# A change to a kernel

A Trainium2 kernel in raw Bass for eight cores. Each change is traced through the code before it is run; then its result is given, and at the end why.

## The inputs

From the reference program:

~~~python
D_MODEL = 1024
BATCH = 16
SEQ = 2048
DEPTH = 4
N_MIXERS = 3
D_FF = 4 * D_MODEL
N_GROUPS = 4
GROUP_DIM = D_MODEL // N_GROUPS
POOL_WINDOWS = (2, 4, 8, 16)
CONV_WIDTH = 31
CONV_PAD = CONV_WIDTH // 2
D_CONV = D_MODEL
NORM_EPS = 1e-6
LN_EPS = 1e-5
RES_SCALE = (2 * DEPTH) ** -0.5
kernel_name = 'hybrid_pool_conv_fourier_encoder'
def setup_inputs(seed: int = 0) -> dict:
    key = jax.random.key(seed)
    keys = iter(jax.random.split(key, 64))
    f32 = jnp.float32
    def dense(shape, fan_in, scale=1.0):
        return jax.random.normal(next(keys), shape, f32) * (scale * fan_in ** -0.5)
    def gain(n):
        return 1.0 + 0.02 * jax.random.normal(next(keys), (n,), f32)
    def bias(n):
        return 0.02 * jax.random.normal(next(keys), (n,), f32)
    inp = {'x': jax.random.normal(next(keys), (BATCH, SEQ, D_MODEL), f32)}
    def mlp_params(i):
        inp[f'l{i}_norm_mlp'] = gain(D_MODEL)
        inp[f'l{i}_mlp_up'] = dense((D_MODEL, D_FF), D_MODEL)
        inp[f'l{i}_mlp_down'] = dense((D_FF, D_MODEL), D_FF, RES_SCALE)
    def pool_params(i):
        inp[f'l{i}_norm_mix'] = gain(D_MODEL)
        inp[f'l{i}_pool_w_in'] = dense((D_MODEL, D_MODEL), D_MODEL)
        inp[f'l{i}_pool_w_group'] = dense((N_GROUPS, GROUP_DIM, GROUP_DIM), GROUP_DIM)
        inp[f'l{i}_pool_scale'] = gain(D_MODEL)
        inp[f'l{i}_pool_w_out'] = dense((D_MODEL, D_MODEL), D_MODEL, RES_SCALE)
        mlp_params(i)
    def conv_params(i):
        inp[f'l{i}_norm_mix'] = gain(D_MODEL)
        inp[f'l{i}_conv_w_in'] = dense((D_MODEL, 2 * D_CONV), D_MODEL)
        inp[f'l{i}_conv_dw'] = dense((CONV_WIDTH, D_CONV), CONV_WIDTH)
        inp[f'l{i}_conv_dw_bias'] = bias(D_CONV)
        inp[f'l{i}_conv_ln_g'] = gain(D_CONV)
        inp[f'l{i}_conv_ln_b'] = bias(D_CONV)
        inp[f'l{i}_conv_w_out'] = dense((D_CONV, D_MODEL), D_CONV, RES_SCALE)
        mlp_params(i)
    def fourier_params(i):
        inp[f'l{i}_norm_mix'] = gain(D_MODEL)
        inp[f'l{i}_fourier_w_in'] = dense((D_MODEL, D_MODEL), D_MODEL)
        inp[f'l{i}_fourier_w_out'] = dense((D_MODEL, D_MODEL), D_MODEL, RES_SCALE)
        mlp_params(i)
    pool_params(0)
    conv_params(1)
    fourier_params(2)
    pool_params(3)
    inp['final_norm'] = gain(D_MODEL)
    return inp
~~~

## The kernel

This version passes the check below. Parts that the changes do not touch are left out, as marked.

~~~python
import math
import contextlib
import numpy as np
import ml_dtypes
import concourse.bass as bass
import concourse.mybir as mybir
from concourse.bass_utils import run_bass_kernel_spmd
F32 = mybir.dt.float32
BF16 = mybir.dt.bfloat16
AF = mybir.ActivationFunctionType
ALU = mybir.AluOpType
POOL_WINDOWS = (2, 4, 8, 16)
KINDS = ("pool", "conv", "four", "pool")
# ... lines 14 to 18 left out
TT = 512
S = 2048
D = 1024
FF = 4096
DC = D // 128
NT = S // TT
DG = 256
GC = 2
TC = S // 128
# ... lines 28 to 38 stand in the diff
        nonlocal off
        lay[name] = off
        off += n
    for li, kind in enumerate(KINDS):
# ... lines 43 to 55 left out
def weight_shapes():
    out = {}
    for li, kind in enumerate(KINDS):
        if kind == "pool":
            out[f"l{li}_pool_w_in"] = (D, D)
            out[f"l{li}_pool_w_group"] = (4, DG, DG)
            out[f"l{li}_pool_w_out"] = (D, D)
        elif kind == "conv":
# ... lines 64 to 72 stand in the diff
def al(x, a=256):
    return (x + a - 1) // a * a
def tile(j):
    return slice(j * TT, (j + 1) * TT)
class Rot:
    def __init__(self, items):
        self.items = list(items)
        self.i = 0
    def next(self):
        v = self.items[self.i % len(self.items)]
        self.i += 1
        return v
class Kit:
# ... lines 86 to 93 left out
    def tick(self, sem, *keys, by=1):
        self.total[sem] += by
        for key in keys:
            self.value[key] = (sem, self.total[sem])
        return self.sem[sem], by
    def at(self, *key):
        sem, n = self.known.get(key, ("const", 1))
        return self.sem[sem], n
    def bank(self, *key):
        return self.ps[:, self.known.get(("bank",) + key, 0), :]
    def take(self, kind, b, key):
        before = self.holder.get((kind, b))
# ... lines 106 to 125 left out
    def vcol(self, name, c=0, n=1):
        o = self.vlay[name] + c
        return self.VEC[:, o:o + n]
    def lay_out(self):
# ... lines 130 to 136 stand in the diff
        self.VEC = v(so, F32, (nv,)); so += nv * 4
        cm = v(so, BF16, (256,)); so += 512
        self.CM = cm
# ... lines 140 to 146 stand in the diff
        self.H_OFF = H
        self.H = v(H, BF16, (DC, S))
        F = 98304
        self.FLEX = F
# ... lines 151 to 156 stand in the diff
        to = F + 2 * FCS * TT * 2
        self.TR = [v(to + i * TT * 4, F32, (TT,)) for i in range(3)]
        L = S + 16
# ... lines 160 to 162 left out
        for _i in range(2):
# ... lines 164 to 167 left out
        for _i in range(2):
# ... lines 169 to 177 left out
        ln = o
        self.DIAG = []
        for _i in range(2):
            self.DIAG.append(v(o, BF16, (CONV_W, 128))); o = al(o + CONV_W * 128 * 2)
        self.SG = [v(o + i * TT * 4, F32, (TT,)) for i in range(2)]; o += 2 * TT * 4
        assert o <= self.W_OFF
        LT = [v(ln + i * TT * 4, F32, (TT,)) for i in range(10)]; ln += 10 * TT * 4
# ... lines 185 to 205 stand in the diff
    number = {}
    for s in range(nseq):
        for li, kind in enumerate(KINDS):
# ... lines 209 to 220 left out
def pe_group(k, e, key, b):
    before = k.take("bank", b, key)
    if before is not None:
        e.wait_ge(*k.at("free", *before))
    return k.ps[:, b, :]
def pe_stats(k, e, n, j, late):
    bank = pe_group(k, e, ("st", n, j), k.rot_s.next())
    for c in range(DC):
        e.wait_ge(*k.at("sq", n, j, c))
        ins = e.matmul(bank, k.ONES, k.SQT[:, c, :] if late else k.H[:, c, tile(j)],
                       start=c == 0, stop=c == DC - 1)
    ins.then_inc(*k.tick("grp", ("st", n, j)))
def pe_h(k, e, n, j, c):
    e.wait_ge(*k.at("h", n, j, c))
def pe_project(k, e, s, li, j, src, rhs):
    w = k.slab(k.num["wout", s, li], DC, D)
    if j == 0:
        e.wait_ge(*k.at("w", k.num["wout", s, li]))
    for oc in range(DC):
        key = ("po", s, li, j, oc)
        bank = pe_group(k, e, key, k.rot_a.next())
        for kc in range(DC):
            if oc == 0:
                e.wait_ge(*k.at(src, s, li, j, kc))
            ins = e.matmul(bank, w[:, kc, oc * 128:(oc + 1) * 128], rhs(kc), start=kc == 0, stop=kc == DC - 1)
        ins.then_inc(*k.tick("grp", key, ("wdone", k.num["wout", s, li])))
def pe_pool(k, e, s, li):
    n = (s, 2 * li)
    def u_tile(ci, j):
        g, oc = divmod(ci, GC)
        num = k.num["pin", s, li, g]
        w = k.slab(num, DC, DG)
        e.wait_ge(*k.at("w", num))
        key = ("pa", s, li, ci, j)
        bank = pe_group(k, e, key, k.rot_a.next())
        for kc in range(DC):
            if ci < 2:
                pe_h(k, e, n, j, kc)
            ins = e.matmul(bank, w[:, kc, oc * 128:(oc + 1) * 128], k.H[:, kc, tile(j)],
                           start=kc == 0, stop=kc == DC - 1)
        ins.then_inc(*k.tick("grp", key))
    def group_out(g):
        w = k.slab(k.num["pin", s, li, g], GC, DG, off=DC * DG * 2)
        for oc in range(GC):
# ... lines 265 to 289 left out
def pe_conv(k, e, s, li):
    n = (s, 2 * li)
    def glu(c, tiles):
        num = k.num["cin", s, li, c]
        wv, wg = k.slab(num, DC, 128), k.slab(num, DC, 128, off=DC * 128 * 2)
        e.wait_ge(*k.at("w", num))
        for j in tiles:
# ... lines 297 to 306 left out
            ins.then_inc(*k.tick("grp", kg, ("wdone", num)))
    ln_banks = {}
    def ln_sums(j, c):
# ... lines 310 to 315 left out
        ins = e.matmul(b1, k.ONES, k.SQ[pair], start=c == 0, stop=c == DC - 1)
        ins.then_inc(*k.tick("grp", ("ls1", s, li, j)))
        e.wait_ge(*k.at("ls", s, li, j, c))
        ins = e.matmul(b2, k.ONES, k.SQ[pair + 1], start=c == 0, stop=c == DC - 1)
        ins.then_inc(*k.tick("grp", ("lmq", s, li, ln_turn(j, c)), ("ls2", s, li, j)))
# ... lines 321 to 328 left out
    for c in range(DC):
        for j in range(NT):
# ... lines 331 to 335 left out
            for t in range(NPE):
                ins = e.matmul(bank, k.DIAG[c % 2][:, t, :], k.V[c][:, j * TT + t:j * TT + t + TT],
                               start=t == 0, stop=t == NPE - 1)
                if t == NPE - 1:
                    ins.then_inc(*k.tick("grp", key))
# ... lines 341 to 345 left out
    e.wait_ge(*k.at("w", k.num["wout", s, li]))
    for j in range(NT):
        for oc in range(DC):
            key = ("po", s, li, j, oc)
            bank = pe_group(k, e, key, k.rot_a.next())
            for kc in range(DC):
                if oc == 0:
                    e.wait_ge(*k.at("y", s, li, j, kc))
                ins = e.matmul(bank, w[:, kc, oc * 128:(oc + 1) * 128], k.SLB[j % 2][:, kc, :],
                               start=kc == 0, stop=kc == DC - 1)
            ins.then_inc(*k.tick("grp", key, ("wdone", k.num["wout", s, li])))
            if j + 2 < NT:
                ln_sums(j + 2, oc)
# ... lines 359 to 436 stand in the diff
    steps = [(b, j) for b in range(NSLAB) for j in range(NT)]
    def up(b, j):
        num = k.num["mlp", s, li, b]
# ... lines 440 to 446 stand in the diff
            bank = pe_group(k, e, key, k.rot_u.next())
            for kc in range(DC):
                if b == 0 and fc == 0:
# ... lines 450 to 452 left out
            ins.then_inc(*k.tick("grp", key))
    def down(i, b, j):
        w = k.slab(k.num["mlp", s, li, b], FCS, D, off=DC * SL * 2)
        for oc in range(DC):
# ... lines 457 to 463 left out
            ins.then_inc(*k.tick("grp", key, ("wdone", k.num["mlp", s, li, b])))
# ... lines 465 to 473 left out
def pe_end(k, e, s):
    more = s + 1 < k.nseq
    if more:
        pe_stats(k, e, (s + 1, 0), 1, False)
    pe_stats(k, e, (s, 8), NT - 1, False)
    if more:
# ... lines 480 to 485 stand in the diff
        pe_stats(k, e, (0, 0), j, False)
    for s in range(k.nseq):
        for li, kind in enumerate(KINDS):
# ... lines 489 to 496 left out
def act_squares(k, e, n, j):
    late = n[1] % 2 == 1
    for c in range(DC):
        e.wait_ge(*k.at("x", n, j, c))
        if late:
            g = k.vcol(f"l{n[1] // 2}_norm_mlp", c)
            e.activation(k.H[:, c, tile(j)], k.X[:, c, tile(j)], AF.Copy, scale=g).then_inc(*k.tick("hm", ("h", n, j, c)))
            if j:
                e.wait_ge(*k.at("st", n, j - 1))
            ins = e.activation(k.SQT[:, c, :], k.X[:, c, tile(j)], AF.Square)
        else:
            if n[1] == 8:
                e.wait_ge(*k.at("up", n[0], 3, NSLAB - 1, j, FCS - 1))
            elif n[1]:
                e.wait_ge(*k.at("up", n[0], n[1] // 2 - 1, NSLAB - 1, j, FCS - 1))
            elif n[0]:
                e.wait_ge(*k.at("st", (n[0] - 1, 8), j))
            ins = e.activation(k.H[:, c, tile(j)], k.X[:, c, tile(j)], AF.Square)
        ins.then_inc(*k.tick("sq", ("sq", n, j, c)))
def act_rms(k, e, n, j):
    if n[1] % 2:
        r = k.RT[j]
    else:
        i = k.rs_turn.next()
        before = k.take("rs", i, (n, j))
        if before is not None:
            e.wait_ge(*k.at("h", *before, DC - 1))
        r = k.RS[i]
    e.wait_ge(*k.at("st", n, j))
    e.activation(r, k.bank("st", n, j), AF.Ln, bias=k.vcol("eps", 0), scale=1.0 / D).then_inc(
        *k.tick("ln", ("free", "st", n, j), ("ln", n, j)))
    e.wait_ge(*k.at("ln", n, j))
    e.activation(r, r, AF.Exp, scale=-0.5).then_inc(*k.tick("r", ("r", n, j)))
def act_pool(k, e, s, li):
    n = (s, 2 * li)
    sc = f"l{li}_pool_scale"
    def u_tile(ci, j):
        if ci >= 2:
            e.wait_ge(*k.at("p", s, li, ci - 2))
        key = ("pa", s, li, ci, j)
        e.wait_ge(*k.at(*key))
        e.activation(k.UB[ci % 2][:, 8 + j * TT:8 + (j + 1) * TT], k.bank(*key), AF.Copy).then_inc(
            *k.tick("evict", ("free",) + key))
# ... lines 540 to 543 left out
        for oc in range(GC):
# ... lines 545 to 568 left out
def act_conv(k, e, s, li):
# ... lines 570 to 574 left out
        key = ("gg", s, li, c, j)
# ... lines 576 to 581 left out
    def ln_parts(j, c):
# ... lines 583 to 586 left out
        if c < DC - 1 or j >= 2:
            e.activation(k.SQ[2 * (q % 2)], k.C[:, c, tile(j)], AF.Copy).then_inc(*k.tick("part", ("lc", s, li, j, c)))
        e.activation(k.SQ[2 * (q % 2) + 1], k.C[:, c, tile(j)], AF.Square).then_inc(*k.tick("part", ("ls", s, li, j, c)))
    def rstd(j):
        e.wait_ge(*k.at("var", s, li, j))
        r = k.RSTD[j % 3]
        e.activation(r, r, AF.Ln, bias=k.vcol("eps", 1)).then_inc(*k.tick("ln", ("lnv", s, li, j)))
        e.wait_ge(*k.at("lnv", s, li, j))
        e.activation(r, r, AF.Exp, scale=-0.5).then_inc(*k.tick("r", ("rstd", s, li, j)))
    def swish(j):
        if j >= 2:
            e.wait_ge(*k.at("po", s, li, j - 2, DC - 1))
        for c in range(DC):
            e.wait_ge(*k.at("t1", s, li, j, c))
            e.activation(k.SLB[j % 2][:, c, :], k.T1[(j * DC + c) % 3], AF.Silu, bias=k.vcol(f"l{li}_conv_ln_b", c),
                         scale=k.vcol(f"l{li}_conv_ln_g", c)).then_inc(*k.tick("evict", ("y", s, li, j, c)))
# ... lines 603 to 625 left out
            swish(j + 1)
    for j in range(NT):
        if j:
# ... lines 629 to 677 stand in the diff
    first = (s + 1, 0)
    more = li == 3 and s + 1 < k.nseq
# ... lines 680 to 686 stand in the diff
        for fc in range(FCS):
            e.wait_ge(*k.at("t", s, li, b, j, fc))
            e.activation(k.A[i % 2][:, fc, :], k.TR[(i * FCS + fc) % 3], AF.Square).then_inc(
# ... lines 690 to 711 left out
def scalar_program(k, e):
    k.rs_turn = Rot([0, 1])
    e.wait_ge(*k.at("const"))
# ... lines 715 to 719 left out
        for li, kind in enumerate(KINDS):
# ... lines 721 to 727 left out
def dve_norm(k, e, n, j):
    g = "final_norm" if n[1] == 8 else f"l{n[1] // 2}_norm_mix"
    r = k.RS[k.which("rs", n, j)]
    e.wait_ge(*k.at("r", n, j))
    if n[1] == 8:
        if j >= 2:
            e.wait_ge(*k.at("out", n[0], j - 2))
        elif n[0]:
            e.wait_ge(*k.at("out", n[0] - 1, j + 2))
        o = k.O[j % 2]
        for c in range(DC):
            ins = e.scalar_tensor_tensor(o[:, c, :], k.X[:, c, tile(j)], k.vcol(g, c), r, ALU.mult, ALU.mult)
        ins.then_inc(*k.tick("h", ("h", n, j, DC - 1)))
        return
    for c in range(DC):
        e.scalar_tensor_tensor(k.H[:, c, tile(j)], k.X[:, c, tile(j)], k.vcol(g, c), r, ALU.mult, ALU.mult).then_inc(
            *k.tick("h", ("h", n, j, c)))
def dve_add(k, e, key, x):
    li, j, oc = key[2], key[-2], key[-1]
    e.wait_ge(*k.at(*key))
    xs = k.X[:, oc, tile(j)]
    e.tensor_tensor(xs, xs, k.bank(*key), ALU.add).then_inc(*k.tick("xadd", ("free",) + key, *x))
def dve_pool(k, e, s, li):
# ... lines 751 to 757 left out
    T, E1 = k.PT, k.E1
# ... lines 759 to 763 left out
        g, oc = divmod(ci, GC)
# ... lines 765 to 788 left out
        ins = e.tensor_tensor(P[:, oc, 0:half], E1[:, 0:half], U[:, 8:8 + half], ALU.subtract)
# ... lines 790 to 801 left out
        for oc in range(DC):
            dve_add(k, e, ("po", s, li, j, oc), [("x", m, j, oc)])
def dve_conv(k, e, s, li):
# ... lines 805 to 813 left out
        key = ("gv", s, li, c, j)
# ... lines 815 to 835 left out
    def normalize(j):
        mean, rs = k.MEAN[j % 3], k.RSTD[j % 3]
        for c in range(DC):
            q = j * DC + c
            t1 = k.T1[q % 3]
            if q >= 3:
                e.wait_ge(*k.at("y", s, li, (q - 3) // DC, (q - 3) % DC))
            e.tensor_tensor(t1, k.C[:, c, tile(j)], mean, ALU.subtract).then_inc(*k.tick("dve", ("t0", s, li, j, c)))
            if c == 0:
                e.wait_ge(*k.at("rstd", s, li, j))
            e.wait_ge(*k.at("t0", s, li, j, c))
            e.tensor_tensor(t1, t1, rs, ALU.mult).then_inc(*k.tick("dve", ("t1", s, li, j, c)))
# ... lines 848 to 858 left out
    for c in range(DC):
# ... lines 860 to 876 left out
        for j in range(NT):
# ... lines 878 to 880 left out
            e.scalar_tensor_tensor(cs, k.bank(*key), k.vcol(f"l{li}_conv_dw_bias", c), cs, ALU.add, ALU.add).then_inc(
                *k.tick("v", ("free",) + key, ("c", s, li, c, j)))
    for j in range(2):
# ... lines 884 to 886 left out
        e.tensor_copy(k.SQ[2 * (q % 2)], k.C[:, DC - 1, tile(j)]).then_inc(*k.tick("v", ("lc", s, li, j, DC - 1)))
        ln_math(j)
    normalize(0)
    for j in range(NT):
        for oc in range(DC):
            dve_add(k, e, ("po", s, li, j, oc), [("x", m, j, oc)])
        if j + 2 < NT:
            ln_math(j + 2)
# ... lines 895 to 929 stand in the diff
    more = li == 3 and s + 1 < k.nseq
    steps = [(b, j) for b in range(NSLAB) for j in range(NT)]
    def up(i):
# ... lines 933 to 935 left out
        for fc in range(FCS):
# ... lines 937 to 941 left out
            e.scalar_tensor_tensor(k.TR[q % 3], k.bank(*key), 0.0, k.RT[j], ALU.max, ALU.mult).then_inc(
# ... lines 943 to 947 left out
        for oc in range(DC):
# ... lines 949 to 959 left out
def vector_program(k, e):
    e.wait_ge(*k.at("const"))
# ... lines 962 to 964 left out
        for li, kind in enumerate(KINDS):
# ... lines 966 to 974 left out
def gpsimd_program(k, e):
    w = k.w
    def load(n, parts):
        if n >= 2:
            e.wait_ge(*k.at("wdone", n - 2))
        for off, dims, src in parts:
            e.dma_start(out=k.slab(n, *dims, off=off), in_=src).then_inc(*k.tick(f"w{n % 2}", ("w", n), by=16))
    for s in range(k.nseq):
        for li, kind in enumerate(KINDS):
            if kind == "pool":
                win, wg, wo = w[f"l{li}_pool_w_in"], w[f"l{li}_pool_w_group"], w[f"l{li}_pool_w_out"]
# ... lines 986 to 988 left out
            elif kind == "conv":
                win, wo = w[f"l{li}_conv_w_in"], w[f"l{li}_conv_w_out"]
                for c in range(DC):
                    load(k.num["cin", s, li, c], [
# ... lines 993 to 1023 stand in the diff
                *k.tick(f"out{j % 2}", ("out", s, j), by=16))
            if s + 1 < k.nseq:
                load_x(s + 1, j)
# ... lines 1027 to 1032 left out
def program(nseq, known):
    nc = bass.Bass("TRN2", target_bir_lowering=False, dynamic_dma_scratch_size=8192)
    k = Kit(nc, known, nseq)
    _lay, nv = vec_layout()
    k.xT = nc.dram_tensor("xT", [nseq, D, S], F32, kind="ExternalInput").ap()
# ... lines 1038 to 1044 stand in the diff
    k.num = plan(nseq)
    with contextlib.ExitStack() as es:
        es.enter_context(nc.allow_low_precision("bf16 matmul operands, fp32 accumulation"))
        k.arena = es.enter_context(nc.sbuf_tensor("arena", [128, ARENA // 4], F32))
        k.ps = es.enter_context(nc.psum_tensor("ps", [128, 8, TT], F32))
        k.lay_out()
        k.sem = {name: es.enter_context(nc.semaphore(f"s_{name}")) for name in SEMS}
# ... lines 1052 to 1063 left out
def pack_vecs(inputs):
    lay, nv = vec_layout()
# ... lines 1066 to 1084 left out
def const_tables():
    bf = ml_dtypes.bfloat16
    cmat = np.zeros((128, 256), np.float32)
    cmat[:, 0:128] = 1.0
    cmat[:, 128:256] = np.eye(128, dtype=np.float32)
    hk = DG // 2
    a = np.arange(DG, dtype=np.float64)
    ang = 2.0 * np.pi * np.outer(a, np.arange(hk, dtype=np.float64)) / DG
    csc = np.zeros((DG, NCOL), np.float64)
    csc[:, 0:hk] = np.cos(ang)
    csc[:, hk:2 * hk] = np.sin(ang)
# ... lines 1096 to 1122 stand in the diff
def kernel(**inputs):
    x = np.asarray(inputs["x"], np.float32)
    ncores = 8
# ... lines 1126 to 1133 left out
~~~

## The check

Each version is built for the chip and then run in the instruction-level simulator with its race detector on. The run must end, and the outputs must be finite and agree with the reference within bounds. A version can fail by a data race, a semaphore race, a deadlock, NaN or inf, wrong values, a read of memory that it has not written, or a refusal by the build. The simulator fills memory that was never written with NaN and refuses most reads of bytes that still belong to an earlier tile.

## Change 1, to the kernel above

~~~diff
--- before.py
+++ after.py
@@ -28,11 +28,11 @@
 SL = 512
 FCS = SL // 128
 NSLAB = FF // SL
-H2 = TC // 2
 NCOL = DG + 2
+HS = S // 2
 ARENA = 220160
-SEMS = ("const", "xin0", "xin1", "xin2", "xin3", "out0", "out1", "w0", "w1", "wx", "t0", "t1",
-        "grp", "sq", "hm", "ln", "r", "evict", "part", "h", "xadd", "v", "dve")
+SEMS = ("const", "xin0", "xin1", "xin2", "xin3", "out0", "out1", "w0", "w1", "wx", "tab",
+        "grp", "sq", "hm", "ln", "r", "evict", "part", "h", "xadd", "v", "dve", "fold", "gx")
 def vec_layout():
     lay, off = {}, 0
     def put(name, n):
@@ -64,9 +64,9 @@
             out[f"l{li}_conv_w_in"] = (D, 2 * D)
             out[f"l{li}_conv_w_out"] = (D, D)
         else:
-            out[f"l{li}_fourier_w_in"] = (D, D)
+            out[f"l{li}_fourier_w_in_t"] = (D, D)
             out[f"l{li}_fourier_w_out_perm"] = (D, D)
-            out[f"l{li}_fourier_w_out_x"] = (128, D)
+            out[f"l{li}_fourier_w_out_x"] = (4, D)
         out[f"l{li}_mlp_up"] = (D, FF)
         out[f"l{li}_mlp_down"] = (FF, D)
     return out
@@ -130,7 +130,7 @@
         lay, nv = vec_layout()
         self.vlay = lay
         v = self.view
-        small = nv * 4 + 512 + GC * NCOL * 2 + 4 * TT * 2 + 2 * TT * 4
+        small = nv * 4 + 512 + GC * NCOL * 2 + 4 * 2 + 520 * 2 + 4 * TT * 2 + 2 * TT * 4
         self.WSLOT = 16384
         so = (ARENA - small) // 256 * 256
         self.W_OFF = so - 2 * self.WSLOT
@@ -140,7 +140,11 @@
         self.ONES = cm[:, 0:128]
         self.IDENT = cm[:, 128:256]
         self.CSC = v(so, BF16, (GC, NCOL)); so += GC * NCOL * 2
-        self.SQ = [v(so + i * TT * 2, BF16, (TT,)) for i in range(4)]; so += 4 * TT * 2
+        self.CE = v(so, BF16, (4,)); so += 8
+        self.ALT = v(so, BF16, (520,)); so += 1040
+        self.SQ = [v(so + i * TT * 2, BF16, (TT,)) for i in range(4)]
+        self.W9 = v(so, BF16, (D,))
+        self.PN = v(so + 2 * D, BF16, (2, TT)); so += 4 * TT * 2
         self.RS = [v(so + i * TT * 4, F32, (TT,)) for i in range(2)]; so += 2 * TT * 4
         self.X = v(0, F32, (DC, S))
         H = 65536
@@ -151,6 +155,7 @@
         rt = F + 16384
         self.RT = [v(rt + i * TT * 4, F32, (TT,)) for i in range(NT)]
         self.SQT = v(rt + NT * TT * 4, BF16, (DC, TT))
+        self.SQH = v(rt + NT * TT * 4, BF16, (2, S))
         oo = rt + NT * TT * 4 + DC * TT * 2
         self.O = [v(oo + i * DC * TT * 4, F32, (DC, TT)) for i in range(2)]
         self.A = [v(F + i * FCS * TT * 2, BF16, (FCS, TT)) for i in range(2)]
@@ -185,21 +190,23 @@
         self.MEAN, self.RSTD, self.MSQ, self.T1 = LT[0:3], LT[3:6], LT[6], LT[7:10]
         self.SLB = [v(ln + i * DC * TT * 2, BF16, (DC, TT)) for i in range(2)]; ln += 2 * DC * TT * 2
         assert ln <= self.W_OFF
-        self.AB = v(H, BF16, (TC, 4, NCOL))
-        o = al(max(F, H + TC * 4 * NCOL * 2))
-        self.UT = v(o, BF16, (DC, S))
-        self.TABS = [v(o + h * 2 * H2 * TT * 2, BF16, (2, H2, TT)) for h in range(2)]
-        o = al(o + DC * S * 2)
-        self.FD = []
+        self.FO = v(F, BF16, (4, DC, TT))
+        self.PQ = v(F, BF16, (4, 4, TT))
+        o = F + 32768
+        self.WCG = v(o, BF16, (DC, 4 * NCOL)); o += DC * 4 * NCOL * 2
+        self.WPM = v(F + 32768, BF16, (2, 4, D))
+        o = al(o)
+        self.TAB = v(o, BF16, (4, 4, TT)); o += 16 * TT * 2
+        self.HT = []
         for _i in range(2):
-            self.FD.append(v(o, BF16, (DC, TT))); o += DC * TT * 2
-        self.F9 = []
-        for _i in range(2):
-            self.F9.append(v(o, BF16, (TT,))); o += TT * 2
-        self.QS = [v(o + i * TT * 4, F32, (TT,)) for i in range(2)]; o += 2 * TT * 4
-        self.A128 = v(o, BF16, (TC, 128)); o += TC * 128 * 2
-        self.W9 = v(o, BF16, (D,)); o += D * 2
+            self.HT.append(v(o, F32, (HS + 2,))); o += (HS + 2) * 4
+        self.E512 = v(o, BF16, (DC,)); o += DC * 2
+        self.UN = v(o, BF16, (9, 4)); o = o + 9 * 4 * 2
+        self.P1024 = v(o, BF16, (8,)); o += 16
         assert o <= self.W_OFF, (o, self.W_OFF)
+        self.UF = v(H, BF16, (4, 4, TT))
+        self.U512 = v(H + 16384, BF16, (TT,))
+        self.BS = self.HT
     def slab(self, n, *dims, off=0):
         return self.view(self.W_OFF + (n % 2) * self.WSLOT + off, BF16, dims)
 def plan(nseq):
@@ -359,78 +366,114 @@
     for j in range(NT - 1):
         pe_stats(k, e, (s, 2 * li + 1), j, True)
 def pe_four(k, e, s, li):
-    n = (s, 2 * li)
+    n, m = (s, 2 * li), (s, 2 * li + 1)
     num = k.num["fin", s, li]
     win = k.slab(num, DC, D)
+    pe_stats(k, e, n, NT - 1, False)
     e.wait_ge(*k.at("w", num))
-    def proj(oc, j):
-        key = ("fu", s, li, oc, j)
-        bank = pe_group(k, e, key, k.rot_a.next())
-        for kc in range(DC):
-            if oc < 2:
-                pe_h(k, e, n, j, kc)
-            ins = e.matmul(bank, win[:, kc, oc * 128:(oc + 1) * 128], k.H[:, kc, tile(j)],
-                           start=kc == 0, stop=kc == DC - 1)
-        ins.then_inc(*k.tick("grp", key, ("wdone", num)))
-    for j in range(NT - 1):
-        proj(0, j)
-    pe_stats(k, e, n, NT - 1, False)
-    for j in range(NT - 1):
-        proj(1, j)
-    proj(0, NT - 1)
-    proj(1, NT - 1)
-    for oc in range(2, DC):
-        for j in range(NT):
-            proj(oc, j)
-    for tc in range(TC):
+    for c in range(DC):
         for g in range(4):
-            key = ("ab", s, li, tc, g)
+            key = ("wc", s, li, c, g)
             bank = pe_group(k, e, key, k.rot_a.next())
             for kc in range(GC):
-                e.wait_ge(*k.at("u", s, li, g * GC + kc, tc // 4))
-                ins = e.matmul(bank[:, 0:NCOL], k.UT[:, g * GC + kc, tc * 128:(tc + 1) * 128], k.CSC[:, kc, :],
+                ins = e.matmul(bank[:, 0:NCOL], win[:, g * GC + kc, c * 128:(c + 1) * 128], k.CSC[:, kc, :],
                                start=kc == 0, stop=kc == GC - 1)
+            ins.then_inc(*k.tick("grp", key, ("wdone", num)))
+    wcg = k.WCG.rearrange("p c (g n) -> p c g n", g=4)
+    for part in range(2):
+        banks = [pe_group(k, e, ("fu", s, li, 2 * part + q // 4, q % 4), q) for q in range(8)]
+        for c in range(DC):
+            if part == 0:
+                e.wait_ge(*k.at("wcg", s, li, c))
+            for q in range(8):
+                f, pc = 2 * part + q // 4, q % 4
+                if q % 4 == 0:
+                    e.wait_ge(*k.at("fold", s, li, f, c))
+                ins = e.matmul(banks[q], k.FO[:, f, c, pc * 128:(pc + 1) * 128],
+                               wcg[:, c, :, part * 128:(part + 1) * 128], start=c == 0, stop=c == DC - 1)
+                if c == DC - 1:
+                    ins.then_inc(*k.tick("grp", ("fu", s, li, f, pc)))
+    bank = pe_group(k, e, ("fn", s, li), 0)
+    e.wait_ge(*k.at("e512", s, li))
+    for q in range(9):
+        for c in range(DC):
+            lhs = k.FO[:, q // 4, c, (q % 4) * 128:(q % 4 + 1) * 128] if q < 8 else k.E512[:, c:c + 1]
+            ins = e.matmul(bank[0:lhs.shape[1], q * 4:q * 4 + 4], lhs, wcg[:, c, :, DG], start=c == 0, stop=c == DC - 1)
+    ins.then_inc(*k.tick("grp", ("fn", s, li)))
+    bank = pe_group(k, e, ("f512", s, li), 1)
+    for c in range(DC):
+        ins = e.matmul(bank[0:1, :], k.E512[:, c:c + 1], wcg[:, c, :, 0:128], start=c == 0, stop=c == DC - 1)
+    ins.then_inc(*k.tick("grp", ("f512", s, li)))
+    e.wait_ge(*k.at("tab", s, li))
+    for f in range(4):
+        for g in range(4):
+            key = ("dft", s, li, f, g)
+            bank = pe_group(k, e, key, k.rot_f.next())
+            for pc in range(4):
+                e.wait_ge(*k.at("u", s, li, f, pc))
+                ins = e.matmul(bank, k.UF[:, f, pc, g * 128:(g + 1) * 128], k.TAB[:, f, pc, :],
+                               start=pc == 0, stop=f > 0 and pc == 3)
+            if f == 0:
+                e.wait_ge(*k.at("u512", s, li))
+                ins = e.matmul(bank, k.U512[0:1, g * 128:(g + 1) * 128], k.ALT[0:1, 0:TT], start=False, stop=True)
             ins.then_inc(*k.tick("grp", key))
-    num = k.num["wout", s, li]
-    wout = k.slab(num, DC, D)
-    for j in range(NT):
+        if f < 2:
+            key = ("dft", s, li, f, 4)
+            bank = pe_group(k, e, key, k.rot_f.next())
+            e.wait_ge(*k.at("un", s, li))
+            for pc in range(4):
+                ins = e.matmul(bank[0:4, :], k.UN[:, 4 * f + pc, :], k.TAB[:, f, pc, :], start=pc == 0, stop=f > 0 and pc == 3)
+            if f == 0:
+                ins = e.matmul(bank[0:4, :], k.UN[0:1, 8, :], k.ALT[0:1, 0:TT], start=False, stop=True)
+            ins.then_inc(*k.tick("grp", key))
+    key = ("d1024", s, li)
+    bank = pe_group(k, e, key, k.rot_f.next())
+    for g in range(4):
+        for pc in range(4):
+            e.matmul(bank[:, g:g + 1], k.UF[:, 0, pc, g * 128:(g + 1) * 128], k.CE[:, pc:pc + 1], start=pc == 0, stop=False)
+        e.matmul(bank[:, g:g + 1], k.U512[0:1, g * 128:(g + 1) * 128], k.ALT[0:1, 0:1], start=False, stop=True)
+    for pc in range(4):
+        e.matmul(bank[0:4, 4:5], k.UN[:, pc, :], k.CE[:, pc:pc + 1], start=pc == 0, stop=False)
+    e.matmul(bank[0:4, 4:5], k.UN[0:1, 8, :], k.ALT[0:1, 0:1], start=False, stop=True).then_inc(*k.tick("grp", key))
+    e.wait_ge(*k.at("w9", s, li))
+    e.wait_ge(*k.at("wpm", s, li, 3))
+    e.wait_ge(*k.at("p1024", s, li))
+    key = ("o1024", s, li)
+    bank = pe_group(k, e, key, k.rot_f.next())
+    for oc in range(DC):
         for g in range(4):
-            for p in range(2):
-                key = ("dft", s, li, j, g, p)
-                bank = pe_group(k, e, key, k.rot_a.next())
-                for tc in range(TC):
-                    if g == 0 and p == 0 and tc % H2 == 0:
-                        e.wait_ge(*k.at("tab", s, li, j, tc // H2))
-                    if j == 0 and p == 0:
-                        e.wait_ge(*k.at("abs", s, li, tc, g))
-                    ins = e.matmul(bank, k.AB[:, tc, g, p * 128:(p + 1) * 128], k.TABS[tc // H2][:, p, tc % H2, :],
-                                   start=tc == 0, stop=tc == TC - 1)
-                ins.then_inc(*k.tick("grp", key))
-        key = ("dft", s, li, j, 4, 0)
-        bank = pe_group(k, e, key, k.rot_a.next())
-        if j == 0:
-            e.wait_ge(*k.at("a128", s, li))
-        for tc in range(TC):
-            ins = e.matmul(bank, k.A128[:, tc, :], k.TABS[tc // H2][:, 0, tc % H2, :], start=tc == 0, stop=tc == TC - 1)
-            if tc == H2 - 1:
-                ins.then_inc(*k.tick("grp", ("tab0", s, li, j)))
-        ins.then_inc(*k.tick("grp", key, ("tab1", s, li, j)))
-        if j == 0:
-            e.wait_ge(*k.at("w", num))
-            e.wait_ge(*k.at("w9", s, li))
-        for oc in range(DC):
-            key = ("po", s, li, j, oc)
-            bank = pe_group(k, e, key, k.rot_a.next())
-            for kc in range(DC):
-                if oc == 0 and kc % 2 == 0:
-                    e.wait_ge(*k.at("y", s, li, j, kc + 1))
-                e.matmul(bank, wout[:, kc, oc * 128:(oc + 1) * 128], k.FD[j % 2][:, kc, :], start=kc == 0, stop=False)
+            e.matmul(bank[:, oc:oc + 1], k.WPM[:, 0, g, oc * 128:(oc + 1) * 128], k.P1024[:, g:g + 1], start=g == 0, stop=False)
+        ins = e.matmul(bank[:, oc:oc + 1], k.W9[0:4, oc * 128:(oc + 1) * 128], k.P1024[0:4, 4:5], start=False, stop=True)
+    ins.then_inc(*k.tick("grp", key))
+    stats = [pe_group(k, e, ("st", m, j), j) for j in range(NT)]
+    def sums(oc):
+        e.wait_ge(*k.at("sq", m, oc))
+        for j in range(NT):
+            ins = e.matmul(stats[j], k.ONES, k.SQH[:, oc % 2, tile(j)], start=oc == 0, stop=oc == DC - 1)
+            ins.then_inc(*k.tick("grp", ("st", m, j), ("sqfree", m, oc)))
+    for oc in range(DC):
+        for p in range(2):
+            key = ("oa", s, li, oc, p)
+            bank = pe_group(k, e, key, k.rot_o.next())
+            for g in range(4):
+                if oc == 0:
+                    e.wait_ge(*k.at("pq", s, li, p, g))
+                e.matmul(bank, k.WPM[:, 0, g, oc * 128:(oc + 1) * 128], k.PQ[:, p, g, :], start=g == 0, stop=False)
             if oc == 0:
-                e.wait_ge(*k.at("f9", s, li, j))
-            ins = e.matmul(bank, k.W9[:, oc * 128:(oc + 1) * 128], k.F9[j % 2], start=False, stop=True)
-            ins.then_inc(*k.tick("grp", key, ("wdone", num)))
-    for j in range(NT - 1):
-        pe_stats(k, e, (s, 2 * li + 1), j, True)
+                e.wait_ge(*k.at("pq", s, li, p, 4))
+            e.matmul(bank, k.W9[0:4, oc * 128:(oc + 1) * 128], k.PN[0:4, p, :], start=False, stop=True).then_inc(
+                *k.tick("grp", key))
+            key = ("ob", s, li, oc, p)
+            bank = pe_group(k, e, key, k.rot_o.next())
+            for g in range(4):
+                if oc == 0:
+                    e.wait_ge(*k.at("pq", s, li, 2 + p, g))
+                ins = e.matmul(bank, k.WPM[:, 1, g, oc * 128:(oc + 1) * 128], k.PQ[:, 2 + p, g, :], start=g == 0, stop=g == 3)
+            ins.then_inc(*k.tick("grp", key))
+        if oc >= 2:
+            sums(oc - 2)
+    sums(DC - 2)
+    sums(DC - 1)
 def pe_mlp(k, e, s, li):
     n = (s, 2 * li + 1)
     nxt = (s, 2 * li + 2)
@@ -440,7 +483,7 @@
         w = k.slab(num, DC, SL)
         if j == 0:
             e.wait_ge(*k.at("w", num))
-        if b == 0 and j == NT - 1:
+        if b == 0 and j == NT - 1 and KINDS[li] != "four":
             pe_stats(k, e, n, j, True)
         for fc in range(FCS):
             key = ("up", s, li, b, j, fc)
@@ -480,6 +523,7 @@
         pe_stats(k, e, (s + 1, 0), 2, False)
 def tensor_program(k, e):
     k.rot_s, k.rot_a = Rot([0, 1]), Rot(range(2, 8))
+    k.rot_f, k.rot_o = Rot([2, 3, 4, 5, 6, 7]), Rot([4, 5, 6, 7])
     k.rot_u, k.rot_d, k.rot_l = Rot([2, 3, 4]), Rot([5, 6, 7]), Rot([4, 5, 6, 7])
     e.wait_ge(*k.at("const"))
     for j in range(NT - 1):
@@ -629,49 +673,66 @@
             act_rms(k, e, m, j - 1)
         act_squares(k, e, m, j)
 def act_four(k, e, s, li):
-    n = (s, 2 * li)
-    m = (s, 2 * li + 1)
+    n, m = (s, 2 * li), (s, 2 * li + 1)
     scale = 1.0 / math.sqrt(S)
-    def u_tile(oc, j):
-        key = ("fu", s, li, oc, j)
+    act_rms(k, e, n, NT - 1)
+    for c in range(DC):
+        for g in range(4):
+            key = ("wc", s, li, c, g)
+            e.wait_ge(*k.at(*key))
+            e.activation(k.WCG[:, c, g * NCOL:(g + 1) * NCOL], k.bank(*key)[:, 0:NCOL], AF.Copy).then_inc(
+                *k.tick("evict", ("free",) + key, ("wcg", s, li, c)))
+    for f in range(4):
+        for pc in range(4):
+            key = ("fu", s, li, f, pc)
+            e.wait_ge(*k.at(*key))
+            e.activation(k.UF[:, f, pc, :], k.bank(*key), AF.Copy).then_inc(
+                *k.tick("evict", ("free",) + key, ("u", s, li, f, pc)))
+    e.wait_ge(*k.at("fn", s, li))
+    un = k.UN.rearrange("p a b -> p (a b)")
+    e.activation(un[:, 0:32], k.bank("fn", s, li)[:, 0:32], AF.Copy)
+    e.activation(un[0:1, 32:36], k.bank("fn", s, li)[0:1, 32:36], AF.Copy).then_inc(
+        *k.tick("evict", ("free", "fn", s, li), ("un", s, li)))
+    e.wait_ge(*k.at("f512", s, li))
+    e.activation(k.U512[0:1, :], k.bank("f512", s, li)[0:1, :], AF.Copy).then_inc(
+        *k.tick("evict", ("free", "f512", s, li), ("u512", s, li)))
+    for f in range(2):
+        for g in range(4):
+            key = ("dft", s, li, f, g)
+            e.wait_ge(*k.at(*key))
+            e.activation(k.PQ[:, f, g, :], k.bank(*key), AF.Copy, scale=scale).then_inc(
+                *k.tick("evict", ("free",) + key, ("pq", s, li, f, g)))
+        key = ("dft", s, li, f, 4)
         e.wait_ge(*k.at(*key))
-        e.activation(k.UT[:, oc, tile(j)], k.bank(*key), AF.Copy).then_inc(
-            *k.tick("evict", ("free",) + key, ("u", s, li, oc, j)))
-    for j in range(NT - 1):
-        u_tile(0, j)
-    act_rms(k, e, n, NT - 1)
-    for j in range(NT - 1):
-        u_tile(1, j)
-    u_tile(0, NT - 1)
-    u_tile(1, NT - 1)
-    for oc in range(2, DC):
-        for j in range(NT):
-            u_tile(oc, j)
-    for tc in range(TC):
-        for g in (0, 2):
-            key = ("ab", s, li, tc, g)
+        e.activation(k.PN[0:4, f, :], k.bank(*key)[0:4, :], AF.Copy, scale=scale).then_inc(
+            *k.tick("evict", ("free",) + key, ("pq", s, li, f, 4)))
+    key = ("d1024", s, li)
+    e.wait_ge(*k.at(*key))
+    e.activation(k.P1024[:, 0:4], k.bank(*key)[:, 0:4], AF.Copy, scale=scale)
+    e.activation(k.P1024[0:4, 4:5], k.bank(*key)[0:4, 4:5], AF.Copy, scale=scale).then_inc(
+        *k.tick("evict", ("free",) + key, ("p1024", s, li)))
+    def chunk(oc):
+        g = k.vcol(f"l{li}_norm_mlp", oc)
+        e.wait_ge(*k.at("x", m, oc))
+        if oc >= 2:
+            e.wait_ge(*k.at("sqfree", m, oc - 2))
+        e.activation(k.SQH[:, oc % 2, :], k.X[:, oc, :], AF.Square).then_inc(*k.tick("sq", ("sq", m, oc)))
+        e.activation(k.H[:, oc, :], k.X[:, oc, :], AF.Copy, scale=g).then_inc(
+            *k.tick("hm", *[("h", m, j, oc) for j in range(NT)]))
+    for oc in range(DC):
+        for p in range(2):
+            q = 2 * oc + p
+            key = ("ob", s, li, oc, p)
+            if q >= 2:
+                e.wait_ge(*k.at("gxb", s, li, q - 2))
             e.wait_ge(*k.at(*key))
-            e.activation(k.AB[:, tc, g, :], k.bank(*key)[:, 0:NCOL], AF.Copy).then_inc(
-                *k.tick("evict", ("free",) + key, ("abs", s, li, tc, g)))
+            e.activation(k.BS[q % 2][:, 0:TT], k.bank(*key), AF.Copy).then_inc(
+                *k.tick("evict", ("free",) + key, ("bs", s, li, q)))
+        if oc:
+            chunk(oc - 1)
+    chunk(DC - 1)
     for j in range(NT):
-        for g in range(4):
-            q = 4 * j + g
-            if q >= 2:
-                e.wait_ge(*k.at("qsfree", s, li, q - 2))
-            key = ("dft", s, li, j, g, 1)
-            e.wait_ge(*k.at(*key))
-            e.activation(k.QS[q % 2], k.bank(*key), AF.Copy, scale=scale).then_inc(
-                *k.tick("evict", ("free",) + key, ("qs", s, li, q)))
-        if j >= 2:
-            e.wait_ge(*k.at("po", s, li, j - 2, DC - 1))
-        key = ("dft", s, li, j, 4, 0)
-        e.wait_ge(*k.at(*key))
-        e.activation(k.F9[j % 2], k.bank(*key), AF.Copy, scale=scale).then_inc(
-            *k.tick("evict", ("free",) + key, ("f9", s, li, j)))
-    for j in range(NT):
-        if j:
-            act_rms(k, e, m, j - 1)
-        act_squares(k, e, m, j)
+        act_rms(k, e, m, j)
 def act_mlp(k, e, s, li):
     n = (s, 2 * li + 1)
     nxt = (s, 2 * li + 2)
@@ -680,7 +741,7 @@
     steps = [(b, j) for b in range(NSLAB) for j in range(NT)]
     def up(i):
         b, j = steps[i]
-        if b == 0 and j == NT - 1:
+        if b == 0 and j == NT - 1 and KINDS[li] != "four":
             act_rms(k, e, n, j)
         if i >= 2:
             e.wait_ge(*k.at("dn", s, li, *steps[i - 2], DC - 1))
@@ -895,35 +956,78 @@
         if j + 1 < NT:
             normalize(j + 1)
 def dve_four(k, e, s, li):
-    n = (s, 2 * li)
+    n, m = (s, 2 * li), (s, 2 * li + 1)
+    dve_norm(k, e, n, NT - 1)
+    for part in range(2):
+        op = ALU.subtract if part else ALU.add
+        for c in range(DC):
+            t, h = k.HT[c % 2], k.H[:, c, :]
+            e.wait_ge(*k.at("h", n, NT - 1, c))
+            if not part:
+                e.tensor_copy(t[:, 0:HS + 1:HS], h[:, 0:HS + 1:HS])
+            elif c < 2:
+                e.memset(t[:, 0:HS + 1:HS], 0.0)
+            e.tensor_tensor(t[:, 1:HS], h[:, 1:HS], h[:, S - 1:HS:-1], op).then_inc(*k.tick("dve", ("ht", s, li, part, c)))
+            e.wait_ge(*k.at("ht", s, li, part, c))
+            if not part:
+                e.tensor_copy(k.E512[:, c:c + 1], t[:, TT:TT + 1]).then_inc(*k.tick("fold", ("e512", s, li)))
+                e.tensor_tensor(k.FO[:, 0, c, :], t[:, 0:TT], t[:, HS:TT:-1], ALU.add).then_inc(
+                    *k.tick("fold", ("fold", s, li, 0, c)))
+                e.tensor_tensor(k.FO[:, 1, c, :], t[:, 0:TT], t[:, HS:TT:-1], ALU.subtract).then_inc(
+                    *k.tick("fold", ("fold", s, li, 1, c)))
+            else:
+                e.tensor_tensor(k.FO[:, 2, c, :], t[:, 0:TT], t[:, HS:TT:-1], ALU.subtract).then_inc(
+                    *k.tick("fold", ("fold", s, li, 2, c)))
+                e.tensor_tensor(k.FO[:, 3, c, :], t[:, 1:TT + 1], t[:, HS - 1:TT - 1:-1], ALU.add).then_inc(
+                    *k.tick("fold", ("fold", s, li, 3, c)))
+    num = k.num["wout", s, li]
+    w = k.slab(num, DC, D)
+    e.wait_ge(*k.at("w", num))
+    e.wait_ge(*k.at("f512", s, li))
+    for g in range(4):
+        e.tensor_tensor(k.WPM[:, 0, g, :], w[:, 2 * g, :], w[:, 2 * g + 1, :], ALU.add)
+        e.tensor_tensor(k.WPM[:, 1, g, :], w[:, 2 * g, :], w[:, 2 * g + 1, :], ALU.subtract).then_inc(
+            *k.tick("fold", ("wpm", s, li, g), ("wdone", num)))
+    scale = 1.0 / math.sqrt(S)
+    for f in range(2, 4):
+        for g in range(4):
+            key = ("dft", s, li, f, g)
+            e.wait_ge(*k.at(*key))
+            e.tensor_scalar(k.PQ[:, f, g, :], k.bank(*key), scale, None, ALU.mult).then_inc(
+                *k.tick("v", ("free",) + key, ("pq", s, li, f, g)))
+    key = ("o1024", s, li)
+    e.wait_ge(*k.at(*key))
+    e.tensor_tensor(k.X[:, :, HS], k.X[:, :, HS], k.bank(*key)[:, 0:DC], ALU.add).then_inc(*k.tick("xadd", ("free",) + key))
+    for oc in range(DC):
+        x = k.X[:, oc, :]
+        for p in range(2):
+            q = 2 * oc + p
+            key = ("oa", s, li, oc, p)
+            bank = k.bank(*key)
+            lo = x[:, p:HS:2]
+            e.wait_ge(*k.at(*key))
+            e.tensor_tensor(lo, lo, bank, ALU.add)
+            if p:
+                hi = x[:, S - 1:HS:-2]
+                ins = e.tensor_tensor(hi, hi, bank, ALU.add)
+            else:
+                hi = x[:, S - 2:HS:-2]
+                ins = e.tensor_tensor(hi, hi, bank[:, 1:TT], ALU.add)
+            ins.then_inc(*k.tick("xadd", ("free",) + key, ("xa", s, li, q)))
+def pool_four(k, e, s, li):
     m = (s, 2 * li + 1)
-    scale = 1.0 / math.sqrt(S)
-    e.memset(k.A128, 0.0).then_inc(*k.tick("dve", ("a0", s, li)))
-    dve_norm(k, e, n, NT - 1)
-    for tc in range(TC):
-        for g in (1, 3):
-            key = ("ab", s, li, tc, g)
-            e.wait_ge(*k.at(*key))
-            e.tensor_copy(k.AB[:, tc, g, :], k.bank(*key)[:, 0:NCOL]).then_inc(
-                *k.tick("v", ("free",) + key, ("abs", s, li, tc, g)))
-    e.wait_ge(*k.at("a0", s, li))
-    e.wait_ge(*k.at("abs", s, li, TC - 1, 2))
-    e.wait_ge(*k.at("abs", s, li, TC - 1, 3))
-    e.tensor_copy(k.A128[:, :, 0:4], k.AB[:, :, :, DG]).then_inc(*k.tick("dve", ("a128", s, li)))
-    for j in range(NT):
-        for g in range(4):
-            q = 4 * j + g
-            if j >= 2 and g == 0:
-                e.wait_ge(*k.at("po", s, li, j - 2, DC - 1))
-            key = ("dft", s, li, j, g, 0)
-            e.wait_ge(*k.at(*key))
-            e.wait_ge(*k.at("qs", s, li, q))
-            b, qs = k.bank(*key), k.QS[q % 2]
-            e.scalar_tensor_tensor(k.FD[j % 2][:, 2 * g, :], b, scale, qs, ALU.mult, ALU.subtract)
-            e.scalar_tensor_tensor(k.FD[j % 2][:, 2 * g + 1, :], b, scale, qs, ALU.mult, ALU.add).then_inc(
-                *k.tick("v", ("free",) + key, ("y", s, li, j, 2 * g + 1), ("qsfree", s, li, q)))
-        for oc in range(DC):
-            dve_add(k, e, ("po", s, li, j, oc), [("x", m, j, oc)])
+    for oc in range(DC):
+        x = k.X[:, oc, :]
+        for p in range(2):
+            q = 2 * oc + p
+            b = k.BS[q % 2]
+            lo = x[:, p:HS:2]
+            hi = x[:, S - 1:HS:-2] if p else x[:, S - 2:HS:-2]
+            e.wait_ge(*k.at("xa", s, li, q))
+            e.wait_ge(*k.at("bs", s, li, q))
+            e.tensor_tensor(lo, lo, b[:, 0:TT], ALU.subtract)
+            e.tensor_tensor(hi, hi, b[:, 0:TT] if p else b[:, 1:TT], ALU.add).then_inc(
+                *k.tick("gx", ("gxb", s, li, q), ("x", m, oc)))
 def dve_mlp(k, e, s, li):
     nxt = (s, 2 * li + 2)
     first = (s + 1, 0)
@@ -993,31 +1097,30 @@
                         (0, (DC, 128), rows(win[:, c * 128:(c + 1) * 128])),
                         (DC * 128 * 2, (DC, 128), rows(win[:, D + c * 128:D + (c + 1) * 128]))])
             else:
-                win, wo = w[f"l{li}_fourier_w_in"], w[f"l{li}_fourier_w_out_perm"]
+                win, wo = w[f"l{li}_fourier_w_in_t"], w[f"l{li}_fourier_w_out_perm"]
                 load(k.num["fin", s, li], [(0, (DC, D), rows(win))])
-                e.dma_start(out=k.W9, in_=w[f"l{li}_fourier_w_out_x"]).then_inc(*k.tick("wx", ("w9", s, li), by=16))
+                e.dma_start(out=k.W9[0:4, :], in_=w[f"l{li}_fourier_w_out_x"]).then_inc(*k.tick("wx", ("w9", s, li), by=16))
             load(k.num["wout", s, li], [(0, (DC, D), rows(wo))])
             up, dn = w[f"l{li}_mlp_up"], w[f"l{li}_mlp_down"]
             for b in range(NSLAB):
+                if b == 2 and kind == "four":
+                    pool_four(k, e, s, li)
                 load(k.num["mlp", s, li, b], [(0, (DC, SL), rows(up[:, b * SL:(b + 1) * SL])),
                                               (DC * SL * 2, (FCS, D), rows(dn[b * SL:(b + 1) * SL, :]))])
 def sync_program(k, e):
     e.dma_start(out=k.VEC, in_=k.vecs).then_inc(*k.tick("const", ("const",), by=16))
     e.dma_start(out=k.CM, in_=k.cmat).then_inc(*k.tick("const", ("const",), by=16))
     e.dma_start(out=k.CSC, in_=k.dftc).then_inc(*k.tick("const", ("const",), by=16))
+    e.dma_start(out=k.CE, in_=k.ce).then_inc(*k.tick("const", ("const",), by=16))
+    e.dma_start(out=k.ALT, in_=k.alt).then_inc(*k.tick("const", ("const",), by=16))
     def load_x(s, j):
         e.dma_start(out=k.X[:, :, tile(j)], in_=k.xT[s][:, tile(j)].rearrange("(c p) t -> p c t", p=128)).then_inc(
             *k.tick(f"xin{j}", *[("x", (s, 0), j, c) for c in range(DC)], by=16))
     for j in range(NT):
         load_x(0, j)
     for s in range(k.nseq):
-        for j in range(NT):
-            for h in range(2):
-                if j == 0:
-                    e.wait_ge(*k.at("ab", s, 2, TC - 1, 3))
-                else:
-                    e.wait_ge(*k.at(f"tab{h}", s, 2, j - 1))
-                e.dma_start(out=k.TABS[h], in_=k.dfts[j, h]).then_inc(*k.tick(f"t{h}", ("tab", s, 2, j, h), by=16))
+        e.wait_ge(*k.at("po", s, 1, NT - 1, DC - 1))
+        e.dma_start(out=k.TAB, in_=k.dfts).then_inc(*k.tick("tab", ("tab", s, 2), by=16))
         for j in range(NT):
             e.wait_ge(*k.at("h", (s, 8), j, DC - 1))
             e.dma_start(out=k.outT[s][:, tile(j)].rearrange("(c p) t -> p c t", p=128), in_=k.O[j % 2]).then_inc(
@@ -1038,7 +1141,9 @@
     k.vecs = nc.dram_tensor("vecs", [128, nv], F32, kind="ExternalInput").ap()
     k.cmat = nc.dram_tensor("cmat", [128, 256], BF16, kind="ExternalInput").ap()
     k.dftc = nc.dram_tensor("dftc", [128, GC, NCOL], BF16, kind="ExternalInput").ap()
-    k.dfts = nc.dram_tensor("dfts", [NT, 2, 128, 2, H2, TT], BF16, kind="ExternalInput").ap()
+    k.dfts = nc.dram_tensor("dfts", [128, 4, 4, TT], BF16, kind="ExternalInput").ap()
+    k.ce = nc.dram_tensor("ce", [128, 4], BF16, kind="ExternalInput").ap()
+    k.alt = nc.dram_tensor("alt", [128, 520], BF16, kind="ExternalInput").ap()
     k.w = {name: nc.dram_tensor(name, list(shape), F32, kind="ExternalInput").ap()
            for name, shape in weight_shapes().items()}
     k.outT = nc.dram_tensor("outT", [nseq, D, S], F32, kind="ExternalOutput").ap()
@@ -1096,27 +1201,32 @@
     csc[:, 2 * hk] = np.cos(np.pi * a)
     csc /= math.sqrt(DG)
     csc = csc.reshape(GC, 128, NCOL).transpose(1, 0, 2)
-    n = np.arange(S, dtype=np.int64)
-    ang2 = 2.0 * np.pi * (np.outer(n, n) % S).astype(np.float64) / S
-    tab = np.stack([np.cos(ang2), np.sin(ang2)], axis=0)
-    tab = tab.reshape(2, 2, H2, 128, NT, TT).transpose(4, 1, 3, 0, 2, 5)
-    return cmat.astype(bf), np.ascontiguousarray(csc).astype(bf), np.ascontiguousarray(tab).astype(bf)
+    i = np.arange(TT)
+    step = 2.0 * np.pi / S
+    tab = np.stack([np.cos(step * np.outer(i, 2 * i)), np.cos(step * np.outer(i, 2 * i + 1)),
+                    np.sin(step * np.outer(i, 2 * i)), np.sin(step * np.outer(i + 1, 2 * i + 1))])
+    tab[3, TT - 1] *= 0.5
+    tab = tab.reshape(4, 4, 128, TT).transpose(2, 0, 1, 3)
+    ce = np.cos(np.pi * i).reshape(4, 128).T
+    alt = np.tile(np.cos(np.pi * np.arange(520)), (128, 1))
+    return {"cmat": cmat.astype(bf), "dftc": csc.astype(bf), "dfts": np.ascontiguousarray(tab).astype(bf),
+            "ce": np.ascontiguousarray(ce).astype(bf), "alt": alt.astype(bf)}
 def make_in_maps(inputs, shards):
-    cmat, csc, tab = const_tables()
-    base = {"vecs": pack_vecs(inputs), "cmat": cmat, "dftc": csc, "dfts": tab}
+    base = dict(const_tables(), vecs=pack_vecs(inputs))
     for name in weight_shapes():
-        if "fourier_w_out_" not in name:
+        if "fourier" not in name:
             base[name] = np.ascontiguousarray(np.asarray(inputs[name], np.float32))
     for li, kind in enumerate(KINDS):
         if kind != "four":
             continue
         wo = np.asarray(inputs[f"l{li}_fourier_w_out"], np.float32)
         perm = np.zeros_like(wo)
-        wx = np.zeros((128, D), np.float32)
+        wx = np.zeros((4, D), np.float32)
         for g in range(4):
             perm[(2 * g) * 128:(2 * g + 1) * 128] = wo[g * DG:g * DG + 128]
             perm[(2 * g + 1) * 128 + 1:(2 * g + 2) * 128] = wo[g * DG + DG - 1:g * DG + 128:-1]
             wx[g] = wo[g * DG + 128]
+        base[f"l{li}_fourier_w_in_t"] = np.ascontiguousarray(np.asarray(inputs[f"l{li}_fourier_w_in"], np.float32).T)
         base[f"l{li}_fourier_w_out_perm"] = perm
         base[f"l{li}_fourier_w_out_x"] = wx
     return [dict(base, xT=x) for x in shards]
~~~

### Trace

1. The diff, hunk by hunk.
   - Constants: `HS` = 1024 is new. Semaphores `t0`/`t1` go; `tab`, `fold`, `gx` arrive.
   - Weight shapes: transposed input weight, 4-row extra output weight.
   - `small` grows by 1048 bytes. `CE` and `ALT` are new; `W9` and `PN` alias `SQ`. `SQH` aliases `SQT` onward.
   - The Fourier layout is replaced: `FO`, `PQ`, `WCG`, `WPM`, `TAB`, `HT`, `E512`, `UN`, `P1024`, and `UF`, `U512` at `H`; `BS` is `HT`.
   - `pe_four`, `act_four`, `dve_four` are rewritten and `pool_four` is new on GpSimd.
   - `pe_mlp`/`act_mlp` skip the last late stats for `four`; `rot_f` and `rot_o` are added.
   - GpSimd calls `pool_four` before mlp slab 2. The sync engine loads `TAB` once per sequence. Tables and input maps are rebuilt.

2. Fourier layout. `F` = 98304. `FO` takes 4·8·512·2 = 32768 bytes, to 131072. `WCG` takes 8·1032·2 = 16512, to 147584, rounded up to 147712. `TAB` takes 16384, to 164096. `HT` takes 2·1026·4 = 8208, to 172304; about 104 bytes follow. `nv` is in left-out lines, but `W_OFF` is near 175,000. The printed assert would hold; the conv assert uses hidden lines and cannot be formed.

3. Does `PQ` or `SQH` damage `FO`? `PQ` (16384 bytes at `F`) covers `FO` 0 and 1. It is written after `dft` groups, which PE issues after all `fu`, `fn` and `f512` matmuls, the last readers of `FO`. `SQH` covers F+24576 to F+32768, `FO` 3, and is written much later, after `("x", m, oc)`. `WPM` covers `WCG`; DVE waits `k.at("f512", s, li)`, and that group is the last reader of `WCG`. Those three overlays are ordered.

4. `W9`/`PN` over `SQ`: the W9 DMA is issued after `load(k.num["fin"...])`, which waits on `wdone` of slab n-2, layer 1's mlp slab 6. PE reaches that only after the conv layer, whose matmuls read `SQ`. Ordered for layer 2.

5. `UF` = `v(H, BF16, (4, 4, TT))` lies at byte 65536, exactly where `self.H = v(H, BF16, (DC, S))` starts. One `UF[:, f]` is 4·512·2 = 4096 bytes; one `H` chunk is 2048·2 = 4096 bytes. So `UF` f occupies `H` chunk f, and `U512` at H+16384 lies in chunk 4. Question: are all reads of the chunk over before ACT writes it?

6. DVE's reads run in two passes. `for part in range(2)` contains `for c in range(DC)`, with `h = k.H[:, c, :]`. Part 0 reads chunks 0 to 7 for the sums. Part 1 starts again at c=0 and reads chunk 0 with `e.tensor_tensor(t[:, 1:HS], h[:, 1:HS], h[:, S - 1:HS:-1], op)`, then chunk 1, up to chunk 7.

7. ACT's write of `UF[:, 0, 0, :]` follows `e.wait_ge(*k.at("fu", s, li, 0, 0))`. PE ticks that key in part 0 at c = 7, q = 0. Its requirement there is `("fold", s, li, 0, 7)`, plus earlier folds and `wcg`. DVE ticks `fold 0,7` in the middle of its part 0, c = 7 body. Afterwards it still has the `fold 1,7` operation and the whole of part 1.

8. Does a return edge hold ACT or DVE? DVE's waits in part 1 are `("h", n, NT - 1, c)`, already met by DVE's own norm, and `("ht", s, li, 1, c)`, its own tick. Neither comes from ACT or PE. ACT waits only for `fu`. PE's `pe_group` for part 1 waits for ACT's `free`, which points the other way. So ACT's write to bytes 65536..66559 (columns 0..511 of chunk 0) has no order against DVE's part 1 read of columns 1..1023 of chunk 0.

9. Middle trip: the groups f=0, pc=1..3 and f=1, pc=0..3 give the same conflict, with chunk 0 columns 512..2047 and all of chunk 1, against DVE part 1 at c=0 and c=1. For f=1, PE's requirement is `fold 1,7`, again before part 1. For f=2 and 3 PE needs `fold 2,7` or `fold 3,7`, both after DVE's last `ht` difference over c=7, so those writes are safe; so is `U512`, after `f512`.

10. Timing: DVE reaches part 1, c=0 one 512-element operation after `fold 0,7`, just as PE finishes its c=7 matmuls and ACT begins evicting. The Trainium skill's overview describes engines as independent processors that synchronize only by semaphores, so nothing implicit separates the two. If ACT lands first, the folded odd part is also built from `UF` values.

11. Remaining places. `TAB` is issued after the last conv `po`, so the conv buffers below it are finished with; the previous sequence's output DMA of `O[1]`, which overlaps it, is waited for in left-out lines. `pool_four` waits `xa` and `bs`; `BS` reuse waits `gxb` q-2; `chunk` waits `x`. GpSimd first loads slabs 0 and 1, needing `wdone` of `fin` (PE) and `wout` (DVE `wpm`), both reached without `pool_four`. No cycle appears.

12. Several groups in one bank (`fn`, `d1024`, `o1024`) run one after another at different columns. The Trainium skill's PSUM page says a starting matmul clears bits and not data, so finished columns survive. `pool_four` touches `X` and `BS` in SBUF only, no PSUM.

13. Weighing: the unordered pair of step 8 is in the happens-before structure on every schedule, with DVE reading `H` chunks 0 and 1 while ACT may write `UF` over them. It occurs in the first sequence, before any output exists. Wrong values could also follow, but the conflict itself comes first. The forecast is that the race detector will report ACT's `UF` write against DVE's part 1 read of `H`.

Verdict before the run: it fails with a data race (chance of passing: 5 in 100).

### Result

The version failed with a data race.

~~~text
RaceCondition: Single-core race (core 0)
WRITE(arena) without proper synchronization with prior op READ(arena) which is DVE instruction #1252, but this WRITE is only synchronized with DVE instructions through #1249.
Prior Instruction I-39549 : DVE TensorTensor out=[dt.float32@arena_set+41025:[[55040, 128], [1, 1023]]] in=[dt.bfloat16@arena_set+32769:[[110080, 128], [1, 1023]], dt.bfloat16@arena_set+34815:[[110080, 128], [-1, 1023]]] op=AluOpType.subtract  update:S[s_dve]++1
Current Instruction I-32635 : ACT Activation out=[dt.bfloat16@arena_set+32768:[[110080, 128], [1, 512]]] in=[dt.float32@ps_set:[[4096, 128], [1, 512]], 0, 1, 0] func=ActivationFunctionType.Copy  update:S[s_evict]++1
~~~

## Trying a fix

Steps 6 to 8 found it. DVE #1252 is the part 1, c=0 subtract reading `H` from 32769. ACT's write at 32768 is `UF[:, 0, 0, :]`, ordered only through #1249, `fold 0,7`. ACT must wait for `ht` of part 1 before chunks 0 and 1.

~~~diff
--- before.py
+++ after.py
@@ -684,4 +684,6 @@
                 *k.tick("evict", ("free",) + key, ("wcg", s, li, c)))
     for f in range(4):
+        if f < 2:
+            e.wait_ge(*k.at("ht", s, li, 1, f))
         for pc in range(4):
             key = ("fu", s, li, f, pc)
~~~

`UF` f fills exactly chunk f, and `ht` of part 1, c=f follows DVE's last read of it. Chunks 2 and 3 are already held by `fold 2,7`. DVE needs nothing from ACT or PE in part 1, so no cycle arises, and no space is added. Remaining risks are interleaved columns of `X` shared by DVE and GpSimd, the output DMA beneath `TAB`, and the numbers. These weigh less than the closed fault. Chance of passing: 77 in 100.

The patched version passed the check.

The pass confirms that the wait on `ht` of part 1 orders ACT's writes to `UF` 0 and 1 after DVE's last reads of those chunks; the patched version was not run on a chip. The patch cures the fault. `UF` stays over `H`, and only the overlap of ACT's first copies with DVE's subtracts on chunks 0 and 1 is given up.

## Why change 1 failed

The rule comes from the code and the message: bytes that another engine reads may be overwritten only after a wait that covers, directly or through other engines, the last read of those bytes.

Before the change, `AB` lay over `H`, but only PE read `H` for the projections. PE issued the `ab` groups after all of them, and the copies into `AB` waited for `ab`.

A chip would be exposed too: the Trainium skill's overview calls unsynchronized concurrent access by independent engines a real hazard. No run shown here displayed corrupted values.

The trace in hindsight. The forecast was right. Steps 5 to 8 decided it, and they hold. One detail of step 3 is wrong: the `f512` group reads `E512` and `WCG`, not `FO`. The last readers of `FO` are `fu` and `fn`, and the ordering there still holds.

Step 9's further pairs (the rest of f = 0, and f = 1 on chunk 1) follow from the code but are not in the message. The patched version orders them as well, and it leaves `UF` 2, `UF` 3 and `U512` as they were, as step 9's closing allows.

Step 10's timing is a guess and is not needed. Step 2's `W_OFF` and step 11's remark on the output DMA of `O[1]` rest partly on left-out lines. The trace named no separate second fault, and the run of the patched version showed none.

To carry over. When a new buffer is laid over an input that another engine reads in several passes, check that the writer's wait covers the last pass's read of the bytes being overwritten, not only the first results computed from that input.
